# A change to a kernel

A Trainium2 kernel in raw Bass. Each change is traced through the code before it is run; then its result is given, and at the end why.

## The inputs

From the reference program:

~~~python
D_MODEL = 1024
BATCH = 1
SEQ = 256
DEPTH = 2
HEAD_DIM = 64
N_A_LAYERS = DEPTH // 2
N_B_LAYERS = DEPTH - N_A_LAYERS
MEM_LEN = 256
MEM_HEADS = 4
MEM_W = MEM_HEADS * HEAD_DIM
CONV_W = D_MODEL - MEM_W
CONV_K = 31
NSA_HEADS = (D_MODEL - MEM_W) // HEAD_DIM
NSA_W = NSA_HEADS * HEAD_DIM
NSA_KV_GROUPS = 2
HEADS_PER_GROUP = NSA_HEADS // NSA_KV_GROUPS
CMP_L = 32
CMP_STRIDE = 16
CMP_HID = 256
SEL_L = 64
N_SEL = 16
WIN = 512
Q_BLOCK = 128
D_FF = 4 * D_MODEL
KV_W = 6 * NSA_KV_GROUPS * HEAD_DIM
A_IN_W = 2 * CONV_W + MEM_W
B_IN_W = NSA_W + MEM_W + 3 * NSA_HEADS
DEPTH_2 = 1
SB_HEADS = 8
SB_HEAD_DIM = 64
MLA_HEADS = 8
QK_NOPE_DIM = 64
QK_ROPE_DIM = 32
V_HEAD_DIM = 64
Q_LORA_RANK = 256
KV_LORA_RANK = 128
SB_WIDTH = SB_HEADS * SB_HEAD_DIM
MLA_WIDTH = MLA_HEADS * V_HEAD_DIM
D_MIX = SB_WIDTH + MLA_WIDTH
IN_COLS = 3 * SB_WIDTH + Q_LORA_RANK + KV_LORA_RANK + QK_ROPE_DIM
D_FF_2 = 2816
CONV_WIDTH = 3
PLE_DIM = 256
ROPE_THETA = 10000.0
NORM_EPS = 1e-6
def setup_inputs(seed=0):
    out = dict(first_inputs(seed))
    for name, value in second_inputs(seed + 1).items():
        if name != "x":
            out[name + "_2"] = value
    return out
def setup_inputs(seed=0):
    import zlib
    import numpy as np
    out = dict(_drawn_inputs(seed))
    spreads = {}
    factors = {'mem_norm_g': 6.416,
     'mem_q_norm_g': 8.0,
     'mem_k_norm_g': 8.0,
     'a_b_glu': 8.0,
     'a_dw_b': 4.307,
     'a_ln_b': 8.0,
     'b_gate_b': 35.692,
     'b_q_norm_g': 6.946,
     'k_norm_g': 7.826,
     'cmp_pe_k': 8.0,
     'cmp_pe_v': 3.367,
     'g_q_lat_2': 8.0,
     'g_kv_lat_2': 3.636,
     'g_grp_sb_2': 12.443,
     'g_grp_mla_2': 11.003,
     'g_post_mix_2': 2.67,
     'conv_b_2': 8.0,
     'g_post_ffn_2': 2.979,
     'g_ple_gate_2': 7.978,
     'b_ple_gate_2': 64.0,
     'g_post_ple_2': 3.126}
    for name, (base, spread) in spreads.items():
        noise = np.random.default_rng([zlib.crc32(name.encode()), seed]).standard_normal(out[name].shape)
        drawn = base * np.exp(spread * noise) if base else spread * noise
        out[name] = __import__('jax').numpy.asarray(drawn.astype(out[name].dtype))
    for name, factor in factors.items():
        out[name] = (out[name] * factor).astype(out[name].dtype)
    return out
~~~

## The kernel

This version passes the check below. Parts that the changes do not touch are left out, as marked.

~~~python
import math
from contextlib import ExitStack
import numpy as np
import concourse.bass as bass
from concourse import mybir
F32 = mybir.dt.float32
F32R = mybir.dt.float32r
BF16 = mybir.dt.bfloat16
I32 = mybir.dt.int32
ALU = mybir.AluOpType
ACT = mybir.ActivationFunctionType
X_AXIS = mybir.AxisListType.X
SEQ = 256
KD = 8
TT = SEQ // 128
# ... lines 16 to 22 left out
SPLIT = 4
# ... lines 24 to 39 left out
    def add(name, rows, columns, width=256, first=0, column=0):
# ... lines 41 to 73 left out
WEIGHT_BLOCKS = weight_blocks()
NBLOCKS = len(WEIGHT_BLOCKS)
DIRECT = ("cmp_k", "cmp_v", "gates", "q_up", "kv_up", "ple")
# ... lines 77 to 87 left out
CONST_AT = {}
# ... lines 89 to 95 left out
        self.branch, self.tt, self.heads, self.outs = branch, tt, heads, outs
        self.group, self.first, self.last = group, first, last
        self.keys = SEQ if branch == "mem" else 128 * (tt + 1)
class GroupUnit:
    def __init__(self, tt, members):
        self.tt, self.members = tt, members
        self.keys = 128 * (tt + 1)
        self.heads = [(g, j, branch) for g, j in members for branch in range(2)]
class Burst:
# ... lines 105 to 112 stand in the diff
    for odd in range(2):
        n = len(units)
        units += [GroupUnit(0, [(0, odd), (0, 2 + odd)]), GroupUnit(0, [(0, 4 + odd), (1, odd)]),
                  GroupUnit(0, [(1, 2 + odd), (1, 4 + odd)])]
        bursts += [Burst(0, 0, odd, (n, n + 1), 0), Burst(0, 1, odd, (n + 1, n + 2), 2)]
    for g in range(2):
        for odd in range(2):
# ... lines 120 to 123 left out
NSA_UNITS, NSA_BURSTS = group_units()
def attention_units(kind):
    units = []
    def group(branch, tt, runs, base):
        for n, heads in enumerate(runs):
# ... lines 129 to 131 left out
        for tt in range(TT):
# ... lines 133 to 135 left out
    else:
        for tt in range(TT):
            step = 4 if tt == 0 else 2
# ... lines 139 to 154 left out
TOKEN_TILES = {"mem_kv0": (2, 4), "mem_kv1": (2, 4), "kv": (4, 6), "s_in": (8, 12)}
def psum_of(stage, t):
    first, end = TOKEN_TILES.get(stage, (0, 0))
    return (stage, t - t % 2) if first <= t < end else (stage, t)
def psum_tiles():
    out = []
    def linear(stage, n, first=0):
        out.extend((stage, t) for t in range(first, first + n) if psum_of(stage, t) == (stage, t))
# ... lines 163 to 230 left out
    linear("b_in", 1, 6)
    linear("kc", 1)
    out.append(("mem1", "T", 3))
    linear("gates", 1)
# ... lines 235 to 250 stand in the diff
    mlp("mlp1", "mlp_in1", "mlp_out1", MLP_CHUNKS, 1)
    normed("smix", "s_in", 14)
    linear("s_lat", 2)
# ... lines 254 to 294 left out
WEIGHT_TILES = []
# ... lines 296 to 299 left out
NTILES = len(WEIGHT_TILES)
WEIGHTS_OF = {tile: w for w, (_, _, tile) in enumerate(WEIGHT_TILES)}
DIRECT_LAST = {"q_up": ("q_up", 7), "kv_up": ("v_up", 1), "ple": ("ple", 7)}
# ... lines 303 to 310 stand in the diff
OUT = {name: n for n, name in enumerate(output_groups())}
OUT_BANK = {}
OUT_TURN = {}
# ... lines 314 to 316 left out
def build(nc, x_in, mem_in, p_in, pos_in, consts_in, weights_in, out):
    ctx = ExitStack()
    with ctx:
        def sb(name, shape, dt=F32):
            return ctx.enter_context(nc.sbuf_tensor(name, shape, dt))
        semaphores = {}
        def sem(name):
            if name not in semaphores:
                semaphores[name] = ctx.enter_context(nc.semaphore(name.replace(".", "_")))
            return semaphores[name]
# ... lines 327 to 331 left out
        with nc.sbuf_tensor("value_hi", [128, 2, 4, 192], F32R) as value_hi:
            pass
        act32 = sb("act32", [128, KD, SEQ])
        with nc.sbuf_tensor("sticks", [128, 8, 384], F32) as sticks:
            pass
        act_parts = sb("act_parts", [128, 2, KD, SEQ], F32R)
        act_hi, act_lo = (act_parts[:, part, :, :] for part in range(2))
        split_hi = sb("split_hi", [128, SPLIT, 1024], F32R)
        split_lo = sb("split_lo", [128, SPLIT, 1024], F32R)
        with nc.sbuf_tensor("mlp_parts", [128, 2, KD, SEQ], F32R) as mlp_parts:
            mlp_hi, mlp_lo = (mlp_parts[:, part, :, :] for part in range(2))
        with nc.sbuf_tensor("query_stack", [128, 12, SEQ], F32R) as query_stack:
# ... lines 344 to 348 left out
        with nc.sbuf_tensor("keep_hi", [128, 4, 384], F32R) as keep_hi:
# ... lines 350 to 352 left out
        with nc.sbuf_tensor("value_lo", [128, 2, 4, 192], F32R) as value_lo:
            pass
        with nc.sbuf_tensor("keep_lo", [128, 4, 384], F32R) as keep_lo:
            pass
        otok = sb("otok", [128, TT, 768])
        with nc.sbuf_tensor("decays", [128, 5, 384], F32) as decays:
            pass
        memk = sb("memk", [128, 2, 2, SEQ])
        memv = sb("memv", [128, 2, TT, 256])
        kd_hi = sb("kd_hi", [128, 2, 2, SEQ], F32R)
        vsw = sb("vsw", [128, TT, 256])
# ... lines 364 to 371 stand in the diff
        negmax = sb("negmax", [128, NSTAT])
        rowmax = sb("rowmax", [128, NSTAT])
        rowsum = sb("rowsum", [128, NSTAT])
        rowinv = sb("rowinv", [128, 16])
        with nc.sbuf_tensor("vbd_hi", [128, 2, 384], F32R) as vbd_hi:
            pass
        tmp = sb("tmp", [128, 2, 512])
        with nc.sbuf_tensor("cmppT_hi", [128, 4, 128], F32R) as cmppT_hi, nc.sbuf_tensor("cmppT_lo", [128, 4, 128], F32R) as cmppT_lo:
            pass
        tmp2 = sb("tmp2", [128, 2, 512])
        ident_b = sb("ident_b", [128, 128], BF16)
        cbias_b = sb("cbias_b", [128, 128], BF16)
        sbias_b = sb("sbias_b", [128, 384], BF16)
        cmpbias_b = sb("cmpbias_b", [128, 32], BF16)
        gate_tok = sb("gate_tok", [128, TT, 36])
        with nc.sbuf_tensor("hidden_parts", [128, 2, 2, KD, SEQ], F32R) as hidden_parts:
            hidden_hi, hidden_lo = (hidden_parts[:, part, :, :, :] for part in range(2))
        with nc.sbuf_tensor("pt_hi", [128, 512 * PT_RING], F32R) as pt_hi, \
                nc.sbuf_tensor("vbd_lo", [128, 2, 384], F32R) as vbd_lo, nc.sbuf_tensor("beside_vbd", [128, 256], F32), \
                nc.sbuf_tensor("pt_lo", [128, 512 * PT_RING], F32R) as pt_lo, nc.sbuf_tensor("kd_lo", [128, 1024], F32R) as kd_lo_:
            pass
        with nc.sbuf_tensor("gate_weights_hi", [128, KD * 36], F32R) as gate_weights_hi, \
                nc.sbuf_tensor("gate_weights_lo", [128, KD * 36], F32R) as gate_weights_lo:
            pass
        temps = sb("temps", [128, 4 * KD * SEQ])
# ... lines 397 to 400 left out
        tkv = hid[:, 6656:6656 + 544].rearrange("p (a t) -> p a t", a=2)
# ... lines 402 to 404 left out
        vbd = hid[:, 3072:3840].rearrange("p (g d) -> p g d", g=2)
        kcmp = hid[:, 3840:3872]
# ... lines 407 to 410 left out
        kd_lo = kd_lo_[:, :].rearrange("p (b g t) -> p b g t", b=2, g=2)
        pt_parts = [pt_hi, pt_lo]
        cmppT_parts = [cmppT_hi, cmppT_lo]
        vbd_parts = [vbd_hi, vbd_lo]
        gate_weights = [part[:, :].rearrange("p (k c) -> p k c", k=KD) for part in (gate_weights_hi, gate_weights_lo)]
        value_parts = [value_hi, value_lo]
# ... lines 417 to 437 left out
        def const(name, a=0, n=None):
            at, width = CONST_AT[name]
# ... lines 440 to 477 left out
        def bank(*tile):
            return banks[TILE[tile] % NPS]
# ... lines 480 to 485 left out
        def emptied(*tile):
            return sem(f"bank_emptied{TILE[tile] % NPS}")
        def wait_emptied(eng, *tile):
            eng.wait_ge(emptied(*tile), TILE[tile] // NPS + 1)
        def obank(name):
            return obanks[OUT_BANK[name]]
# ... lines 492 to 497 left out
        def flat(ap):
            return ap.rearrange("p a b -> p (a b)")
        def bcast(ap, n):
            return ap.unsqueeze(2).to_broadcast([ap.shape[0], ap.shape[1], n])
        def rows(ap, n):
            return ap.unsqueeze(1).to_broadcast([ap.shape[0], n, ap.shape[1]])
        RC = {"mem": 0, "mix0": 2, "mlp0": 4, "mix1": 6, "mlp1": 8, "smix": 10, "postmix": 12, "ffn": 14,
# ... lines 505 to 516 left out
        def _(sp_):
            def load(b):
                _, _, kts, _, width = WEIGHT_BLOCKS[b]
# ... lines 520 to 532 left out
        def _(pe):
# ... lines 534 to 541 left out
            def mm(dst, lhsT, rhs, start=True, stop=True):
                return nc.tensor.matmul(dst, lhsT, rhs, start=start, stop=stop)
            def ready(last):
                last.then_inc(sem("psum_ready"), 1)
            def product(dst, stationary, moving, start, stop):
                for n, (i, j) in enumerate(((0, 0), (0, 1), (1, 0))):
                    last = mm(dst, stationary[i], moving[j], start and n == 0, stop and n == 2)
                return last
            def split_tile(stage, t):
                w = WEIGHTS_OF[stage, t]
                low_ready(pe, w)
                kts = WEIGHT_BLOCKS[WEIGHT_TILES[w][0]][2]
# ... lines 554 to 558 left out
            def linear_halves(stage, first, count, parts, arriving=None):
                for t in range(first, first + count):
                    w, kts = split_tile(stage, t)
# ... lines 562 to 567 left out
            def linear(stage, first, count, act, arriving=None, arrivals=KD):
                for t in range(first, first + count):
                    w, kts = split_tile(stage, t)
                    dst = take(stage, t)
                    for k in range(kts):
                        if arriving is not None and t == first and k < arrivals:
                            pe.wait_ge(sem(arriving), k + 1)
                        last = product(dst[:, 0:SEQ], [part[:, k, :] for part in w], [part[:, k, :] for part in act],
                                       k == 0, k == kts - 1)
                    ready(last)
            def linear_tokens(stage, first, count, act):
                for t in range(first, first + count, 2):
# ... lines 580 to 582 left out
                    kts = WEIGHT_BLOCKS[WEIGHT_TILES[WEIGHTS_OF[stage, t]][0]][2]
# ... lines 584 to 632 left out
            def head_bcast(name):
                nt = HEAD_NORMS[name]
                wait_inverted(pe, name)
                for pair in range(nt // 2):
                    dst = take(f"{name}.bc", pair)
                    for k in (2 * pair, 2 * pair + 1):
                        for tt in range(TT):
                            c = RC[name] + tt * 2 * nt + 2 * k
                            at = (k % 2) * SEQ + 128 * tt
# ... lines 642 to 652 left out
            def scores(kind, u, n):
                dst = take(kind, "S", n)
                for i, h in enumerate(u.heads):
# ... lines 656 to 664 left out
                    if masked:
                        at = i * u.keys + 128 * u.tt
# ... lines 667 to 675 left out
            def outputs(kind, u, n):
                slot = (FIRST_UNIT[kind] + n) % 2
                wait_emptied(pe, kind, "T", n)
# ... lines 679 to 682 left out
                for i, h in enumerate(u.heads):
                    for k in range(nk):
# ... lines 685 to 688 left out
                        at = 64 * u.outs[i]
# ... lines 690 to 710 left out
            def group_scores(n):
                u = NSA_UNITS[n]
                dst = take("nsa", "S", n)
                tok = slice(128 * u.tt, 128 * u.tt + 128)
                width = 2 * u.keys
                for i, (g, j) in enumerate(u.members):
                    both = dst[:, width * i:width * i + width].rearrange("p (b k) -> p b k", b=2)
                    for part in (kd_hi, kd_lo):
                        mm(both, query_stack[:, 6 * g + j, tok], part[:, :, g, 0:u.keys], part is kd_hi, False)
                    last = mm(both[:, :, 128 * u.tt:128 * u.tt + 128], ident_b[:, :], rows(cbias_b[:, :], 2), False, True)
                ready(last)
# ... lines 722 to 736 stand in the diff
                for n in range(4):
                    last = transpose(dst[0:96, 128 * n:128 * n + 128], cmpp[:, n, :])
                ready(last)
            def group_transposed(n):
                pe.wait_ge(sem("nsa.scaled"), n + 1)
                dst = take("nsa", "T", n)
# ... lines 743 to 783 stand in the diff
                    if w + 2 < n:
# ... lines 785 to 797 stand in the diff
            def mlp(name, into, back, signal, sizes, per, act):
                for n in range(len(sizes) + 1):
                    if n == 0 and per == 2:
# ... lines 801 to 816 left out
            def block_ready(name, r=0):
                b = BLOCK_AT[name, r, 0]
                pe.wait_ge(sem(f"weights_in{b % RING}"), 16 * (b // RING + 1))
                _, _, kts, _, width = WEIGHT_BLOCKS[b]
# ... lines 821 to 830 left out
            pe.wait_ge(sem("mem.act"), 2)
# ... lines 832 to 888 left out
            def linear_beside_compress(t, n, half):
                dense, kts = split_tile("b_in", t)
# ... lines 891 to 1093 left out
        def _(act):
            own = [0]
            def settle(ins):
                own[0] += 1
                ins.then_inc(sem("scalar_step"), 1)
                act.wait_ge(sem("scalar_step"), own[0])
# ... lines 1100 to 1118 left out
            def pump(stage, t):
                split_high(act, WEIGHTS_OF[stage, t] + SPLIT)
            def high(dst, src, signal):
                copy(dst, src).then_inc(sem(signal), 1)
# ... lines 1123 to 1137 left out
                        wait_tile(act, kind, "T", n - 2)
# ... lines 1139 to 1272 left out
                wait_tile(act, "b_in", t)
# ... lines 1274 to 1281 left out
            def query_roots(name, src, done):
                c, n = RC[name], 4 if name == "mq" else 12
                for tt in range(TT):
                    at = c + n * tt + (6 if name == "nsa" and done == "qb" else 0)
# ... lines 1286 to 1292 left out
                    wait_tile(act, "mem1", "T", n - 2)
# ... lines 1294 to 1300 left out
            def memory_probs(n):
                wait_tile(act, "mem1", "T", n)
                if n >= 2:
                    act.wait_ge(sem("mem1.outputs"), n - 1)
                copy(probsT[:, n % 2, :], bank("mem1", "T", n)[:, :]).then_inc(emptied("mem1", "T", n), 1)
            for t in range(2):
                wait_tile(act, "b_in", t)
                do(sq[:, t, :], bank("b_in", t)[:, 0:SEQ], ACT.Square)
                copy(q[:, 6 + t, :], bank("b_in", t)[:, 0:SEQ], const("g_memq1")).then_inc(emptied("b_in", t), 1)
# ... lines 1310 to 1315 left out
            act.wait_ge(sem("query_eps"), 1)
# ... lines 1317 to 1325 left out
            copy(flat(cmph[:, 0, :, :]), bank("cmp_k", 0)[:, 0:64]).then_inc(emptied("cmp_k", 0), 1)
# ... lines 1327 to 1332 left out
            copy(smalls[:, 32:44], bank("qa.stat", 0)[:, 0:12]).then_inc(emptied("qa.stat", 0), 1)
# ... lines 1334 to 1336 left out
            do(flat(cmph[:, 0, :, :]), flat(cmph[:, 0, :, :]), ACT.Gelu_apprx_tanh).then_inc(sem("hidden_k"), 1)
            query_tile(6)
            wait_tile(act, "cmp_v", 0)
            do(flat(cmph[:, 1, :, :]), bank("cmp_v", 0)[:, 0:64], ACT.Gelu_apprx_tanh).then_inc(emptied("cmp_v", 0), 1)
# ... lines 1341 to 1344 left out
            query_roots("nsa", smalls[:, 32:44], "qa").then_inc(sem("qa.root"), 1)
            memory_probs(3)
            for t in (4, 5):
                pump("b_in", t)
            wait_tile(act, "kc.norm", 0)
# ... lines 1350 to 1365 stand in the diff
                if n >= 3:
                    wait_tile(act, "nsa", "T", n - 3)
                ps = bank("nsa", "S", n)
# ... lines 1369 to 1375 left out
                last.then_inc(emptied("nsa", "S", n), 1)
            def group_high_probs(n):
                wait_tile(act, "nsa", "T", n)
                if n >= PT_RING:
                    act.wait_ge(sem("nsa.outputs"), sum(burst.covered[0] <= n - PT_RING for burst in NSA_BURSTS))
                slot = n % PT_RING
                high(pt_parts[0][:, 512 * slot:512 * slot + 512], bank("nsa", "T", n)[:, :], "nsa.high_probs")
            def group_high_outputs(burst):
                act.wait_ge(sem("nsa.outputs"), NSA_BURSTS.index(burst) + 1)
                high(act_hi[:, 3 * burst.g:3 * burst.g + 3, 128 * burst.tt:128 * burst.tt + 128],
                     obank(("nsa", burst.tt, burst.g))[:, 0:384].rearrange("p (j t) -> p j t", j=3), "nsa.high_outputs")
            for w in range(len(NSA_UNITS) + 4):
                if w < len(NSA_UNITS):
# ... lines 1389 to 1394 stand in the diff
                    act.wait_ge(sem("cmp.centered"), 1)
                    do(flat(cmpp), flat(cmpp), ACT.Exp).then_inc(sem("cmp.probs"), 1)
                if w == CMP_TRANSPOSED + 1:
# ... lines 1398 to 1404 stand in the diff
                pump("s_in", t)
            for t in range(0, 4, 2):
                token_pair("s_in", 8 + t, sbv[:, :, 128 * t:128 * t + 256], "smix")
# ... lines 1408 to 1414 left out
            do(flat(sq[:, 0:2, :]), flat(lat[:, 0:2, :]), ACT.Square).then_inc(sem("qlat.squares"), 1)
# ... lines 1416 to 1433 left out
            def stick_logs(heads):
                act.wait_ge(sem("scalar_step"), own[0])
# ... lines 1436 to 1502 left out
                    wait_tile(act, "up", 2 * c + i)
# ... lines 1504 to 1556 left out
            def tt_(dst, a, b, op):
                return nc.gpsimd.tensor_tensor(dst, a, b, op)
# ... lines 1559 to 1572 left out
            wait_tile(pool, "kv", 0)
# ... lines 1574 to 1581 left out
        def _(dve):
            own = [0]
            def step(ins):
                own[0] += 1
                ins.then_inc(sem("vector_step"), 1)
            def settle(ins=None):
                if ins is not None:
                    step(ins)
                dve.wait_ge(sem("vector_step"), own[0])
            def tt_(dst, a, b, op):
                return nc.vector.tensor_tensor(dst, a, b, op)
            def ts(dst, a, s, op, s2=None, op2=None):
                if op2 is None:
                    return nc.vector.tensor_scalar(dst, a, s, None, op)
                return nc.vector.tensor_scalar(dst, a, s, s2, op, op2)
            def stt(dst, a, s, b, op0, op1):
                return nc.vector.scalar_tensor_tensor(out=dst, in0=a, scalar=s, in1=b, op0=op0, op1=op1)
            inversions, sums = [0], [0]
            def invert(name, n):
                wait_emptied(dve, f"{name}.stat", 0)
                c = RC[name]
                assert inverted[inversions[0]] == name
                inversions[0] += 1
                nc.vector.reciprocal(rc[:, c:c + n], smalls[:, c:c + n]).then_inc(sem("inverted"), 1)
# ... lines 1606 to 1608 left out
            def pump(stage, t):
                split_low(dve, "vector", WEIGHTS_OF[stage, t] + SPLIT)
            def low(dst_, src, high_, signal):
                tt_(dst_, src, high_.bitcast(F32), ALU.subtract).then_inc(sem(signal), 1)
# ... lines 1613 to 1663 left out
                        wait_tile(dve, kind, "S", w)
# ... lines 1665 to 1670 left out
                        wait_tile(dve, kind, "T", w - 1)
                        nc.vector.tensor_copy(probsT[:, slot, 0:n], bank(kind, "T", w - 1)[:, 0:n])\
# ... lines 1673 to 1822 left out
            for c in range(CONV_TILES):
                dve.wait_ge(sem("mixed0.high"), c + 1)
# ... lines 1825 to 1861 left out
            for t in range(4):
                dst = tkv[:, t, 0:SEQ] if t < 2 else ksraw[:, t - 2, :]
                scaled(("kv", t), dst, bank("kv", t)[:, 0:SEQ], rb[:, :])
                if t >= 2:
                    pump("kv", t)
                for k in (2 * t, 2 * t + 1):
                    low_of_x(k, act_hi, act_lo, "g_mix1", "queries")
# ... lines 1869 to 1876 stand in the diff
                    for par in range(2):
                        for half in range(2):
                            pe_ = const(f"pe_{n}", 16 * par + 8 * half, 8)[64 * g:64 * g + 64, :]
# ... lines 1880 to 1898 stand in the diff
                dve.wait_ge(sem("nsa.high_queries"), t - 1)
                for i in range(2):
                    h, half = 2 * (t - 2) + i, slice(64 * i, 64 * i + 64)
                    stt(query_stack[64:128, h, :], bank("b_in", t)[half, 0:SEQ], const("g_bq")[half, :],
                        query_stack[0:64, h, :].bitcast(F32), ALU.mult, ALU.subtract)\
                        .then_inc(emptied("b_in", t) if i else sem("nsa.queries"), 1)
                if t < 4:
                    pump("b_in", t)
            def memory_maximum(n):
# ... lines 1908 to 1910 left out
                wait_tile(dve, "mem1", "S", n)
                settle(nc.vector.reduce_max(rowmax[:, c:c + 2], bank("mem1", "S", n)[:, :].rearrange("p (h k) -> p h k", h=2), X_AXIS))
                stt(negmax[:, c:c + 2], rowmax[:, c:c + 2], -1.0, rc[:, f:f + 3:2], ALU.mult, ALU.mult).then_inc(sem("negmax"), 1)
            def memory_scaled(n):
                c = STAT_COL["mem1", n]
                wait_emptied(dve, "mem1", "S", n)
                inv = rowinv[:, 2 * (n % 2):2 * (n % 2) + 2]
                settle(nc.vector.reciprocal(inv, rowsum[:, c:c + 2]))
                for i in range(2):
                    part = probs[:, n % 2, 256 * i:256 * i + 256]
                    last = ts(part, part, inv[:, i:i + 1], ALU.mult)
                last.then_inc(sem("mem1.scaled"), 1)
# ... lines 1923 to 1927 left out
            def query_factors(name, first, width, stride):
                c = RC[name] + first
                view = slice(c, c + TT * stride)
                src, dst = (part[:, view].rearrange("p (t h) -> p t h", t=TT)[:, :, 0:width] for part in (smalls, rc))
                settle(nc.vector.reciprocal(dst, src))
            query_tile(2)
            wait_emptied(dve, "mq.stat", 0)
# ... lines 1935 to 1942 stand in the diff
            query_tile(4)
            memory_maximum(2)
            memory_scaled(2)
            query_tile(5)
            dve.wait_ge(sem("gates.high_weights"), 1)
# ... lines 1948 to 1952 left out
            for c in range(2):
                wait_emptied(dve, "cmp_v", 0)
                for g in range(2):
                    last = nc.vector.tensor_copy(cmph6[:, c, g, :, :], rows(cmph[:, 1, c, 16 * g:16 * g + 16], 6))
            last.then_inc(sem("cmph6"), 1)
            dve.wait_ge(sem("qa.root"), 1)
            query_factors("nsa", 0, 6, 12)
# ... lines 1960 to 1967 stand in the diff
                last = stt(gate_tok[:, tt, :], bank("gates", 0)[:, 36 * tt:36 * tt + 36], rc[:, c:c + 1], const("b_gate"),
                           ALU.mult, ALU.add)
            settle(last)
# ... lines 1971 to 1978 stand in the diff
                    bcast(const("headblock")[0:96, :], 64), ALU.mult).then_inc(sem("vbd"), 1)
            dve.wait_ge(sem("vbd"), 2)
# ... lines 1981 to 2003 stand in the diff
            def compressed_scaled():
                dve.wait_ge(sem("cmp.probs"), 1)
                settle(nc.vector.reduce_sum(csum, cp, X_AXIS))
                settle(ts(csum, csum, 1e-30, ALU.max))
                settle(nc.vector.reciprocal(csum, csum))
                gates_all = flat(gate_tok[:, :, :]).rearrange("p (h b) -> p h b", b=3)
                settle(tt_(csum, csum, gates_all[:, :, 0], ALU.mult))
                tt_(cp, cp, bcast(csum, 16), ALU.mult).then_inc(sem("cmp.scaled"), 1)
            def low_compressed_probs():
                dve.wait_ge(sem("nsa.high_cmp_probs"), 1)
                tt_(flat(cmppT_parts[1][0:96, :, :]), bank("cmp.T", 0)[0:96, :],
                    flat(cmppT_parts[0][0:96, :, :]).bitcast(F32), ALU.subtract).then_inc(emptied("cmp.T", 0), 1)
            def low_memory_outputs():
                for tt in range(TT):
                    dve.wait_ge(sem("mem1.high"), tt + 1)
                    part = slice(128 * tt, 128 * tt + 128)
                    group = ("mem1", "mem", tt, 0)
                    tt_(act_lo[:, 6:8, part], obank(group)[:, 0:256].rearrange("p (a t) -> p a t", a=2),
                        act_hi[:, 6:8, part].bitcast(F32), ALU.subtract).then_inc(out_emptied(group), 1)
            def group_maximum(n):
                u = NSA_UNITS[n]
                c, m = STAT_COL["nsa", n], len(u.heads)
                wait_tile(dve, "nsa", "S", n)
                settle(nc.vector.reduce_max(rowmax[:, c:c + m], bank("nsa", "S", n)[:, :].rearrange("p (s k) -> p s k", k=u.keys),
                                            X_AXIS, negate=True))
                f, one = first_head(u)
                tt_(*(part[:, c:c + m].rearrange("p (h b) -> p h b", b=2) for part in (negmax, rowmax)),
                    bcast(rc[:, RC["nsa"] + 12 * u.tt + f:RC["nsa"] + 12 * u.tt + f + one:2], 2), ALU.mult).then_inc(sem("negmax"), 1)
# ... lines 2032 to 2034 left out
            def group_scaled(n):
                u = NSA_UNITS[n]
                c, m = STAT_COL["nsa", n], len(u.heads)
                wait_emptied(dve, "nsa", "S", n)
# ... lines 2039 to 2048 left out
            def group_low_probs(n):
                dve.wait_ge(sem("nsa.high_probs"), n + 1)
                part = slice(512 * (n % PT_RING), 512 * (n % PT_RING) + 512)
                tt_(pt_parts[1][:, part], bank("nsa", "T", n)[:, :], pt_parts[0][:, part].bitcast(F32), ALU.subtract)\
                    .then_inc(emptied("nsa", "T", n), 1)
            def group_low_outputs(n, burst):
                dve.wait_ge(sem("nsa.high_outputs"), n + 1)
                part = slice(3 * burst.g, 3 * burst.g + 3), slice(128 * burst.tt, 128 * burst.tt + 128)
                group = ("nsa", burst.tt, burst.g)
# ... lines 2058 to 2075 stand in the diff
                    group_low_probs(w - 2)
# ... lines 2077 to 2083 stand in the diff
            for t in range(4):
                wait_tile(dve, "s_in", t)
                stt(q[:, t, :], bank("s_in", t)[:, 0:SEQ], QK_SCALE, rb[:, :], ALU.mult, ALU.mult)\
# ... lines 2087 to 2108 left out
            ts(sin_arg, ang, SIN_LIMIT, ALU.min, -SIN_LIMIT, ALU.max).then_inc(sem("angles"), 1)
# ... lines 2110 to 2167 left out
                nc.vector.tensor_copy(osb[:, pair, :], obank(("sb", pair))[:, 0:SEQ]).then_inc(out_emptied(("sb", pair)), 1)
# ... lines 2169 to 2269 left out
                dve.sem_inc(emptied("up", 2 * c), 1)
# ... lines 2271 to 2284 left out
                            ins.then_inc(emptied("up", 2 * c + 1) if i else sem("ffn.gate"), 1)
# ... lines 2286 to 2341 left out
def _pack_weights(i):
# ... lines 2343 to 2347 left out
    kv = i["w_kv"]
    part = [kv[:, 128 * n:128 * n + 128] for n in range(6)]
    b = i["b_w_in"][0]
    s = i["w_in_2"][0]
    up = i["w_up_2"][0]
# ... lines 2353 to 2371 left out
    for n, (name, r0, kts, c0, width) in enumerate(WEIGHT_BLOCKS):
        block = full[name][128 * r0:128 * (r0 + kts), c0:c0 + width]
        step = width if name in DIRECT else 128
# ... lines 2375 to 2377 left out
def _pack_consts(i):
    import numpy as _np
    out = _np.zeros((128, NCONST), _np.float32)
    def put(name, a):
        a = _np.asarray(a)
        at, width = CONST_AT[name]
# ... lines 2384 to 2439 left out
def kernel(**inputs):
# ... lines 2441 to 2451 left out
    args = [nc.dram_tensor(n, a.shape, _mybir.dt.from_np(a.dtype), kind="ExternalInput").ap() for n, a in arrays.items()]
    args.append(nc.dram_tensor("out_0", [128, KD * SEQ], _mybir.dt.float32, kind="ExternalOutput").ap())
# ... lines 2454 to 2457 left out
~~~

## The check

Each version is built for the chip and then run in the instruction-level simulator with its race detector on. The run must end, and the outputs must be finite and agree with the reference within bounds. A version can fail by a data race, a semaphore race, a deadlock, NaN or inf, wrong values, a read of memory that it has not written, or a refusal by the build. The simulator fills memory that was never written with NaN and refuses most reads of bytes that still belong to an earlier tile.

## Change 1, to the kernel above

~~~diff
--- before.py
+++ after.py
@@ -105,8 +105,10 @@
     def __init__(self, tt, g, odd, covered, skipped):
         self.tt, self.g, self.odd, self.covered, self.skipped = tt, g, odd, covered, skipped
         self.first, self.last = odd == 0, odd == 1
+        self.whole = tt == 0
+        self.by_unit = tt == 1 and g == 1 and odd == 1
+        self.outputs_at = covered[-1] + (4 if self.whole or self.by_unit else 5)
 PT_RING = 6
-CMP_SCORES = 1
 CMP_TRANSPOSED = 5
 def group_units():
     units, bursts = [], []
@@ -235,16 +237,14 @@
     linear("kc.norm", 1)
     linear("b_in", 1, 7)
     linear("vc", 1)
-    out.append(("nsa", "S", 0))
     linear("qb.stat", 1)
-    out.append(("nsa", "S", 1))
+    out.extend(("nsa", "S", n) for n in range(2))
+    linear("cmp.S", 2)
     n = len(NSA_UNITS)
     for w in range(n):
         if w + 2 < n:
             out.append(("nsa", "S", w + 2))
         out.append(("nsa", "T", w))
-        if w == CMP_SCORES:
-            linear("cmp.S", 2)
         if w == CMP_TRANSPOSED:
             linear("cmp.T", 1)
     linear("out1", 8)
@@ -303,8 +303,9 @@
 def low_part_engines():
     out = []
     for w, (_, _, (stage, t)) in enumerate(WEIGHT_TILES):
+        ahead_of_out1 = stage == "out1" and t < SPLIT
         beside_conv = w >= SPLIT and (stage in ("a_in", "mem_kv0", "mem_kv1") or (stage == "out0" and t < SPLIT))
-        out.append("gpsimd" if beside_conv or (w >= SPLIT and w % 4 == 1 and stage != "up") else "vector")
+        out.append("gpsimd" if ahead_of_out1 or beside_conv or (w >= SPLIT and w % 4 == 1 and stage != "up") else "vector")
     return out
 LOW_ENGINE = low_part_engines()
 LOW_COUNT = [LOW_ENGINE[:w + 1].count(LOW_ENGINE[w]) for w in range(NTILES)]
@@ -364,8 +365,7 @@
         smalls = sb("smalls", [128, 80])
         rc = sb("rc", [128, 80])
         query_eps = sb("query_eps", [128, TT])
-        kcmp_hi = sb("kcmp_hi", [128, 32], F32R)
-        kcmp_lo = sb("kcmp_lo", [128, 32], F32R)
+        kcmp_parts = sb("kcmp_parts", [128, 2, 32], F32R)
         rb = sb("rb", [128, SEQ])
         square_sum = sb("square_sum", [128, SEQ])
         unused_roots = sb("unused_roots", [128, 16])
@@ -722,15 +722,15 @@
             def compressed_scores():
                 pe.wait_ge(sem("kcmp"), 1)
                 pe.wait_ge(sem("cmpbias"), 1)
+                for t in range(2, KD):
+                    wait_emptied(pe, "b_in", t)
                 for tt in range(TT):
                     dst = take("cmp.S", tt)
+                    both = dst[:, 0:384].rearrange("p (h b n) -> p h b n", h=12, b=2)
                     for h in range(12):
-                        own = dst[:, 16 * h:16 * h + 16]
-                        for part in (kcmp_hi, kcmp_lo):
-                            mm(own, query_stack[:, h, 128 * tt:128 * tt + 128],
-                               part[:, 16 * (h // 6):16 * (h // 6) + 16], part is kcmp_hi, False)
-                        last = mm(own, ident_b[:, :], cmpbias_b[:, 16 * tt:16 * tt + 16], False, True)
-                    ready(last)
+                        mm(both[:, h, :, :], query_stack[:, h, 128 * tt:128 * tt + 128],
+                           kcmp_parts[:, :, 16 * (h // 6):16 * (h // 6) + 16], True, False)
+                    ready(mm(both[:, :, 0, :], ident_b[:, :], rows(cmpbias_b[:, 16 * tt:16 * tt + 16], 12), False, True))
             def compressed_transposed():
                 pe.wait_ge(sem("cmp.scaled"), 1)
                 dst = take("cmp.T", 0)
@@ -743,41 +743,50 @@
                 for i in range(4):
                     last = transpose(dst[:, 128 * i:128 * i + 128], probs[:, n % 3, 128 * i:128 * i + 128])
                 ready(last)
-            def group_outputs(burst):
+            def begin_outputs(burst):
                 group = ("nsa", burst.tt, burst.g)
-                dst = obank(group)[:, 0:384].rearrange("p (j t) -> p j t", j=3)
                 if burst.first:
                     own_obank(group)
-                for n in burst.covered:
+                return obank(group)[:, 0:384].rearrange("p (j t) -> p j t", j=3)
+            def compressed_outputs(burst):
+                dst = begin_outputs(burst)
+                pe.wait_ge(sem("nsa.compressed_values"), 1)
+                wait_emptied(pe, "cmp.T", 0)
+                for j in range(3):
+                    product(dst[:, j, :], [part[0:96, burst.g, 128 * j:128 * j + 128] for part in vbd_parts],
+                            [part[0:96, 2 * burst.tt + burst.g, :] for part in cmppT_parts], False, False)
+            def group_outputs(burst, branches, unit=None):
+                dst = begin_outputs(burst)
+                for n in burst.covered if unit is None else burst.covered[unit:unit + 1]:
                     wait_emptied(pe, "nsa", "T", n)
                 blocks = [part.rearrange("p (b t) -> p b t", t=128) for part in pt_parts]
                 first = 4 * (burst.covered[0] % PT_RING)
                 kts = burst.tt + 1
-                if burst.last:
-                    pe.wait_ge(sem("nsa.compressed_values"), 1)
-                    wait_emptied(pe, "cmp.T", 0)
-                    for j in range(3):
-                        product(dst[:, j, :], [part[0:96, burst.g, 128 * j:128 * j + 128] for part in vbd_parts],
-                                [part[0:96, 2 * burst.tt + burst.g, :] for part in cmppT_parts], False, False)
-                for branch in range(2):
+                for branch in branches:
                     for k in range(kts):
                         if burst.tt == 0:
                             at, stride = first + burst.skipped + branch, 2
                         else:
                             at, stride = first + 2 * branch + k, 4
-                        last = product(dst, [part[:, k, 2 * branch + burst.g, 64 * burst.odd:64 * burst.odd + 128]
-                                             for part in value_parts],
-                                       [part[:, at:at + 2 * stride + 1:stride, :] for part in blocks],
+                        heads = slice(at, at + 2 * stride + 1, stride)
+                        if unit is not None:
+                            at += unit * stride
+                            heads = slice(at, at + 1)
+                        own_dst = dst if unit is None else dst[:, unit:unit + 1, :]
+                        last = product(own_dst, [part[:, k, 2 * branch + burst.g, 64 * burst.odd:64 * burst.odd + 128]
+                                                 for part in value_parts],
+                                       [part[:, heads, :] for part in blocks],
                                        burst.first and branch == 0 and k == 0, burst.last and branch == 1 and k == kts - 1)
-                last.then_inc(sem("nsa.outputs"), 1)
+                if branch == 1 and unit in (None, 2):
+                    last.then_inc(sem("nsa.outputs"), 1)
             def group_attention():
                 n = len(NSA_UNITS)
                 pe.wait_ge(sem("nsa.keys"), 4)
-                pe.wait_ge(sem("nsa.queries"), 2)
-                group_scores(0)
                 pe.wait_ge(sem("nsa.queries"), 6)
                 query_heads_stat("qb", 5, 3)
+                group_scores(0)
                 group_scores(1)
+                compressed_scores()
                 pe.wait_ge(sem("nsa.values"), 2)
                 pe.wait_ge(sem("nsa.zeros"), 2)
                 for w in range(n + 3):
@@ -785,13 +794,18 @@
                         group_scores(w + 2)
                     if w < n:
                         group_transposed(w)
-                    if w == CMP_SCORES:
-                        compressed_scores()
                     if w == CMP_TRANSPOSED:
                         compressed_transposed()
                     for burst in NSA_BURSTS:
-                        if burst.covered[-1] == w - 3:
-                            group_outputs(burst)
+                        end = burst.covered[-1]
+                        if burst.last and w == end + (3 if burst.whole else 2):
+                            compressed_outputs(burst)
+                        if burst.by_unit and end - 2 <= w - 3 <= end:
+                            group_outputs(burst, (0, 1), w - 3 - (end - 2))
+                        elif burst.whole and w == end + 3:
+                            group_outputs(burst, (0, 1))
+                        elif not burst.whole and not burst.by_unit and end + 3 <= w <= end + 4:
+                            group_outputs(burst, (w - end - 3,))
             projected = (act_hi, act_lo)
             def chunk_of(n):
                 return [part[:, n % 2, :, :] for part in (hidden_hi, hidden_lo)]
@@ -1350,16 +1364,14 @@
             do(krms[:, 32:64], bank("kc.norm", 0)[:, 0:32], ACT.Sqrt, const("eps6"), 1.0 / 64)\
                 .then_inc(emptied("kc.norm", 0), 1)
             query_tile(7)
-            act.wait_ge(sem("vbd"), 2)
-            high(vbd_parts[0][0:96, :, :], vbd[0:96, :, :], "nsa.high_compressed_values")
+            act.wait_ge(sem("mem1.outputs"), 4)
+            for tt in range(TT):
+                high(act_hi[:, 6:8, 128 * tt:128 * tt + 128],
+                     obank(("mem1", "mem", tt, 0))[:, 0:256].rearrange("p (a t) -> p a t", a=2), "mem1.high")
             wait_tile(act, "qb.stat", 0)
             query_roots("nsa", bank("qb.stat", 0), "qb").then_inc(emptied("qb.stat", 0), 1)
             act.wait_ge(sem("gates.negated"), 1)
             do(flat(gate_tok[:, :, :]), flat(gate_tok[:, :, :]), ACT.Exp).then_inc(sem("gates.exp"), 1)
-            act.wait_ge(sem("mem1.outputs"), 4)
-            for tt in range(TT):
-                high(act_hi[:, 6:8, 128 * tt:128 * tt + 128],
-                     obank(("mem1", "mem", tt, 0))[:, 0:256].rearrange("p (a t) -> p a t", a=2), "mem1.high")
             def group_exponentials(n):
                 u = NSA_UNITS[n]
                 act.wait_ge(sem("negmax"), FIRST_UNIT["nsa"] + n + 1)
@@ -1389,6 +1401,9 @@
                     group_exponentials(w)
                 if 2 <= w < len(NSA_UNITS) + 2:
                     group_high_probs(w - 2)
+                if w == 1:
+                    act.wait_ge(sem("vbd"), 2)
+                    high(vbd_parts[0][0:96, :, :], vbd[0:96, :, :], "nsa.high_compressed_values")
                 if w in (2, 3):
                     pump("b_in", 4 + w)
                 if w == CMP_TRANSPOSED - 2:
@@ -1398,7 +1413,7 @@
                     wait_tile(act, "cmp.T", 0)
                     high(flat(cmppT_parts[0][0:96, :, :]), bank("cmp.T", 0)[0:96, :], "nsa.high_cmp_probs")
                 for burst in NSA_BURSTS:
-                    if burst.last and burst.covered[-1] == w - 4:
+                    if burst.last and burst.outputs_at == w:
                         group_high_outputs(burst)
             mlp(1, "smix", act_hi, "g_smix", "s_in")
             for t in range(2, 8):
@@ -1869,8 +1884,10 @@
             wait_tile(dve, "kv", 4)
             for t in (4, 5):
                 pump("kv", t)
-            dve.wait_ge(sem("tkv.padded"), 1)
-            for a, n in enumerate("kv"):
+            invert("ks", 8)
+            c = RC["mix1"]
+            stt(query_eps[:, :], smalls[:, c:c + TT], 64e-6, smalls[:, c:c + TT], ALU.mult, ALU.mult).then_inc(sem("query_eps"), 1)
+            def compress_windows(a, n):
                 wait_emptied(dve, "kv", a)
                 for g in range(2):
                     src = tkv[64 * g:64 * g + 64, a, :].rearrange("p (n s) -> p s n", s=16)
@@ -1880,19 +1897,18 @@
                             last = tt_(windows[64 * par:64 * par + 64, a, 8 * half:8 * half + 8, 16 * g:16 * g + 16],
                                        src[:, par:16:2, half:half + 16], bcast(pe_, 16), ALU.add)
                 last.then_inc(sem(f"windows_{n}"), 1)
-            invert("ks", 8)
-            c = RC["mix1"]
-            stt(query_eps[:, :], smalls[:, c:c + TT], 64e-6, smalls[:, c:c + TT], ALU.mult, ALU.mult).then_inc(sem("query_eps"), 1)
+            dve.wait_ge(sem("tkv.padded"), 1)
+            compress_windows(0, "k")
             values = vsw[:, :, :].rearrange("p k (b d) -> p k b d", b=4)
             for n, at in enumerate((0, 128)):
                 dve.wait_ge(sem("nsa.high_values"), n + 1)
                 low(value_parts[1][:, :, :, at:at + 64], values, value_parts[0][:, :, :, at:at + 64], "nsa.values")
-            for t in range(2):
-                pump("b_in", t)
             wait_tile(dve, "ks.bc", 0)
             for br in range(2):
                 stt(ksraw[:, br, :], ksraw[:, br, :], const("g_k", 1 + br, 1), bank("ks.bc", 0)[:, 256 * br:256 * br + 256],
                     ALU.mult, ALU.mult).then_inc(sem("nsa.normed_keys"), 1)
+            for t in range(2):
+                pump("b_in", t)
             dve.wait_ge(sem("nsa.normed_keys"), 2)
             dve.sem_inc(emptied("ks.bc", 0), 1)
             def query_tile(t):
@@ -1935,8 +1951,9 @@
             query_factors("mq", 0, 4, 4)
             memory_maximum(0)
             memory_maximum(1)
+            memory_scaled(0)
+            compress_windows(1, "v")
             low_keys(0)
-            memory_scaled(0)
             query_tile(3)
             low_keys(1)
             memory_scaled(1)
@@ -1960,8 +1977,8 @@
             wait_emptied(dve, "kc.norm", 0)
             settle(nc.vector.reciprocal(krms[:, 64:96], krms[:, 32:64]))
             settle(stt(kcmp, kraw, const("g_k", 0, 1), krms[:, 64:96], ALU.mult, ALU.mult))
-            settle(nc.vector.tensor_copy(kcmp_hi[:, :], kcmp))
-            low(kcmp_lo[:, :], kcmp, kcmp_hi[:, :], "kcmp")
+            settle(nc.vector.tensor_copy(kcmp_parts[:, 0, :], kcmp))
+            low(kcmp_parts[:, 1, :], kcmp, kcmp_parts[:, 0, :], "kcmp")
             wait_tile(dve, "gates", 0)
             for tt in range(TT):
                 c = RC["mix1"] + tt
@@ -1971,8 +1988,6 @@
             dve.sem_inc(emptied("gates", 0), 1)
             ts(flat(gate_tok[:, :, :]), flat(gate_tok[:, :, :]), -1.0, ALU.mult, 80.0, ALU.min).then_inc(sem("gates.negated"), 1)
             query_tile(7)
-            for t in (4, 5):
-                pump("b_in", t)
             wait_tile(dve, "vc", 0)
             for g in range(2):
                 tt_(vbd[0:96, g, :].rearrange("p (h d) -> p h d", h=6), rows(bank("vc", 0)[0:96, 64 * g:64 * g + 64], 6),
@@ -1981,23 +1996,23 @@
             dve.sem_inc(emptied("vc", 0), 1)
             wait_emptied(dve, "qb.stat", 0)
             query_factors("nsa", 6, 6, 12)
-            dve.wait_ge(sem("gates.exp"), 1)
-            settle(ts(flat(gate_tok[:, :, :]), flat(gate_tok[:, :, :]), 1.0, ALU.add))
-            settle(nc.vector.reciprocal(flat(gate_tok[:, :, :]), flat(gate_tok[:, :, :])))
-            dve.wait_ge(sem("nsa.high_compressed_values"), 1)
-            low(vbd_parts[1][0:96, :, :], vbd[0:96, :, :], vbd_parts[0][0:96, :, :], "nsa.compressed_values")
             cmax, csum = smalls[:, 0:24], smalls[:, 32:56]
             cs = flat(cmps).rearrange("p (h k) -> p h k", k=16)
             cp = flat(cmpp).rearrange("p (h k) -> p h k", k=16)
             def compressed_centered():
                 for tt in range(TT):
                     wait_tile(dve, "cmp.S", tt)
+                    both = bank("cmp.S", tt)[:, 0:384].rearrange("p (h b n) -> p h b n", h=12, b=2)
+                    own_heads = cs[:, 12 * tt:12 * tt + 12, :]
+                    step(nc.vector.tensor_copy(own_heads, both[:, :, 1, :]))
+                    settle()
+                    tt_(own_heads, own_heads, both[:, :, 0, :], ALU.add).then_inc(emptied("cmp.S", tt), 1)
+                for tt in range(TT):
+                    own_heads = cs[:, 12 * tt:12 * tt + 12, :]
                     f = RC["nsa"] + 12 * tt
-                    step(tt_(cs[:, 12 * tt:12 * tt + 12, :], bank("cmp.S", tt)[:, 0:192].rearrange("p (h k) -> p h k", k=16),
-                             bcast(rc[:, f:f + 12], 16), ALU.mult))
+                    wait_emptied(dve, "cmp.S", tt)
+                    step(tt_(own_heads, own_heads, bcast(rc[:, f:f + 12], 16), ALU.mult))
                 settle()
-                for tt in range(TT):
-                    dve.sem_inc(emptied("cmp.S", tt), 1)
                 settle(nc.vector.reduce_max(cmax, cs, X_AXIS))
                 settle(ts(cmax, cmax, -1e15, ALU.max))
                 tt_(cp, cs, bcast(cmax, 16), ALU.subtract).then_inc(sem("cmp.centered"), 1)
@@ -2058,18 +2073,21 @@
                 tt_(act_lo[:, part[0], part[1]], obank(group)[:, 0:384].rearrange("p (j t) -> p j t", j=3),
                     act_hi[:, part[0], part[1]].bitcast(F32), ALU.subtract).then_inc(out_emptied(group), 1)
             group_maximum(0)
+            group_maximum(1)
+            low_memory_outputs()
+            dve.wait_ge(sem("gates.exp"), 1)
+            settle(ts(flat(gate_tok[:, :, :]), flat(gate_tok[:, :, :]), 1.0, ALU.add))
+            settle(nc.vector.reciprocal(flat(gate_tok[:, :, :]), flat(gate_tok[:, :, :])))
+            compressed_centered()
             finished = [burst for burst in NSA_BURSTS if burst.last]
             for w in range(len(NSA_UNITS) + 4):
-                if w + 1 < len(NSA_UNITS):
+                if 1 <= w < len(NSA_UNITS) - 1:
                     group_maximum(w + 1)
                 if w < len(NSA_UNITS):
                     group_scaled(w)
-                if w == 0:
-                    low_memory_outputs()
-                if w in (2, 3):
-                    pump("b_in", 4 + w)
-                if w == CMP_SCORES + 1:
-                    compressed_centered()
+                if w == 1:
+                    dve.wait_ge(sem("nsa.high_compressed_values"), 1)
+                    low(vbd_parts[1][0:96, :, :], vbd[0:96, :, :], vbd_parts[0][0:96, :, :], "nsa.compressed_values")
                 if w == CMP_TRANSPOSED - 1:
                     compressed_scaled()
                 if 2 <= w < len(NSA_UNITS) + 2:
@@ -2077,7 +2095,7 @@
                 if w == CMP_TRANSPOSED + 1:
                     low_compressed_probs()
                 for n, burst in enumerate(finished):
-                    if burst.covered[-1] == w - 4:
+                    if burst.outputs_at == w:
                         group_low_outputs(n, burst)
             mlp(1, act_hi, act_lo, "g_smix", "smix")
             norm_of("smix", "s_in")
~~~

### Trace

1. Hunks in order.
- Burst gains `whole`, `by_unit`, `outputs_at`; `CMP_SCORES` goes.
- `psum_tiles`: S 0, S 1 and cmp.S 0, 1 now follow qb.stat, ahead of S 2.
- `low_part_engines`: out1 tiles 0..3 go to gpsimd.
- `kcmp_hi`, `kcmp_lo` become `kcmp_parts` [128, 2, 32] F32R, the same bytes.
- `compressed_scores`: per head one matmul of 32 columns, then one bias matmul over 12 heads.
- `group_outputs` is divided by branch or unit; `compressed_outputs` is separate; the TensorE loop is re-timed.
- ScalarE: mem1.high moves earlier, the vbd high part moves to w == 1, and high outputs use `outputs_at`.
- VectorE: windows are split by k and v, b_in pumps move or go, kcmp writes are renamed, gates and vbd low move, and `compressed_centered` reads two halves and runs before the loop.

2. PSUM order. The list is b_in 7, vc, qb.stat, S0, S1, cmp.S0, cmp.S1, S2, T0, S3, T1. TensorE issues `query_heads_stat("qb", 5, 3)`, `group_scores(0)`, `group_scores(1)`, `compressed_scores()`, then at w=0 S2 and T0, and at w=1 S3 and T1. The two orders agree from qb.stat on. NPS stands in omitted lines, so which bank each tile reuses is not established.

3. Is any engine cycle created before the loop? VectorE runs maximum(0), maximum(1), `low_memory_outputs` (waits mem1.high 1, 2), waits gates.exp, then centers. ScalarE issues mem1.high after mem1.outputs 4, then qb roots, then gates.exp after gates.negated, which VectorE signals before query_tile(7). TensorE needs kcmp, cmpbias, the b_in empties and nsa.queries for cmp.S, and VectorE supplies its part before `group_maximum(0)`. At w=1 ScalarE waits vbd 2, signalled much earlier, and VectorE waits nsa.high_compressed_values after scaled(1). ScalarE reaches that copy after exponentials(1), which needs negmax from maximum(1), already issued. No cycle closes here.

4. Are the low query halves present at cmp.S? VectorE's query_tile sends its i=0 increment to nsa.queries and its i=1 increment to `emptied("b_in", t)`. TensorE now has `for t in range(2, KD): wait_emptied(pe, "b_in", t)`, so t = 2..7, heads 0..11, are covered.

5. Shapes in `compressed_scores`. `both` is columns 0..383 as (h, b, n): head h owns 32h..32h+31, with hi scores at 32h..32h+15 and lo scores at 32h+16..32h+31. The moving operand `kcmp_parts[:, :, 16*(h//6):...]` is [128, 2, 16], 32 columns, equal to the destination. The bias moving operand is [128, 12, 16] and the destination `both[:, :, 0, :]` is [128, 12, 16] with head step 32. 384 fp32 is 1536 bytes, inside one bank. The kcmp hi part is written to `kcmp_parts[:, 0, :]` and settled; the lo part follows into index 1 and signals kcmp, so both are written before the read.

6. Do the start flags keep the sums? The score matmul reads `kcmp_parts[...], True, False`, so start is true for every h. The bias matmul has start False. The Trainium skill's PSUM page says that a first matmul clears the has_written bits of the whole 2 KiB bank over the quadrants it writes, leaving data, and that a matmul without it overwrites where the bit is clear.
- h=0: bits cleared, columns 0..31 written and set.
- h=1: all bits of the bank cleared, 0..31 among them; 32..63 set.
- h=5: only 160..191 set.
- h=11: only 352..383 set.
The output has 128 token partitions, so every quadrant is cleared each time.

7. The bias matmul then writes columns 32h..32h+15 for h=0..11. For h=11 columns 352..367 have the bit set, so bias is added to the hi score. For h=0..10 the bit is clear, so the bias replaces the hi score. The lo columns keep their data. This holds for tt=0 and tt=1. In the earlier version each head ran hi, lo, bias before the next head's start, so the later clearing cost nothing. Here it comes between score and bias.

8. Does VectorE repair it? It copies `both[:, :, 1, :]` to cs and adds `both[:, :, 0, :]`. For 11 of 12 heads the sum is bias plus q times the rounding remainder of kcmp. The main q·kcmp term is gone. The factors, maximum, Exp and sum follow on that, so unmasked compressed keys get nearly equal probability. The values are finite: masked entries keep the bias and `ts(cmax, cmax, -1e15, ALU.max)` stands. The result is scaled by the gate, goes through vbd into the nsa output, and on into out1.

9. Hazards in the new centering. The copy into cs is followed by `settle()` before the add reads it. The add has one PSUM input, which the VectorE limit permits. The second loop waits on `emptied("cmp.S", tt)`, which the add itself increments on completion, so the factor multiply is ordered after it. The last multiply is settled before reduce_max.

10. Attention outputs. Start stays only at `burst.first and branch == 0 and k == 0`, over the full dst. For a tt=1 first burst ending at e, branch 0 goes at w=e+3 and branch 1 at e+4. Its odd partner ends at e+3, so its compressed part goes at e+5, after the start. The by_unit burst ends at n-1: units 0, 1, 2 go at w=n, n+1, n+2, the loop's last trip; compressed goes at w=n+1 with start False into bits already set. The increment falls on unit 2 only, one per burst. `outputs_at` is end+4 = n+3, the last trip of the n+4 loops. By their start flags and trips, these sums hold.

11. Ring reuse: high_probs(s+6) is at ScalarE trip s+8, and branch 1 of units s..s+2 is at TensorE trip s+6, so the wait can be met.

12. Pumps. VectorE drops b_in 4..7, and `ahead_of_out1` assigns out1 0..3 to gpsimd. The gpsimd loop is in omitted lines; b_in 4..7 plus SPLIT fits out1 0..3, yet its ordering cannot be checked. The users of windows_v and any overlay under the moved `compress_windows(1, "v")` are also omitted.

13. Weighing. The bias overwrite is certain on every schedule, since matmuls complete in program order. Unseen lines leave small room for a race or a hang. The forecast is finite but wrong outputs, from compressed scores lost for eleven of twelve heads.

Verdict before the run: it gives wrong values (chance of passing: 5 in 100).

### Result

The version failed with a data race.

~~~text
RaceCondition: Single-core race (core 0)
WRITE(kd_lo) without proper synchronization with prior op READ(temps) which is DVE instruction #597, but this WRITE is only synchronized with DVE instructions through #594.
Prior Instruction I-11401 : DVE TensorTensor wait:S[bank_emptied3]>=20 out=[dt.float32@temps_set+1536:[[8192, 64], [32, 8], [1, 16]]] in=[dt.float32@temps_set+6928:[[8192, 64], [2, 8], [16, 16]], dt.float32@consts_set+600:[[2290, 64], [1, 8], [0, 16]]] op=AluOpType.add 
Current Instruction I-11410 : DVE TensorTensor wait:S[nsa_high_keys]>=1 out=[dt.float32r@kd_lo_set:[[1024, 64], [512, 2], [1, 256]]] in=[dt.float32@temps_set+6144:[[8192, 64], [1, 512]], dt.float32@kd_hi_set:[[1024, 64], [512, 2], [1, 256]]] op=AluOpType.subtract  update:S[nsa_keys]++1
  Fil
~~~

## Why change 1 failed

Another version passed the same check. Against the failing version:

~~~diff
--- before.py
+++ after.py
@@ -729,7 +729,7 @@
                     both = dst[:, 0:384].rearrange("p (h b n) -> p h b n", h=12, b=2)
                     for h in range(12):
                         mm(both[:, h, :, :], query_stack[:, h, 128 * tt:128 * tt + 128],
-                           kcmp_parts[:, :, 16 * (h // 6):16 * (h // 6) + 16], True, False)
+                           kcmp_parts[:, :, 16 * (h // 6):16 * (h // 6) + 16], h == 0, False)
                     ready(mm(both[:, :, 0, :], ident_b[:, :], rows(cmpbias_b[:, 16 * tt:16 * tt + 16], 12), False, True))
             def compressed_transposed():
                 pe.wait_ge(sem("cmp.scaled"), 1)
@@ -776,7 +776,7 @@
                         last = product(own_dst, [part[:, k, 2 * branch + burst.g, 64 * burst.odd:64 * burst.odd + 128]
                                                  for part in value_parts],
                                        [part[:, heads, :] for part in blocks],
-                                       burst.first and branch == 0 and k == 0, burst.last and branch == 1 and k == kts - 1)
+                                       burst.first and branch == 0 and k == 0, burst.last and branch == 1 and k == kts - 1 and unit in (None, 2))
                 if branch == 1 and unit in (None, 2):
                     last.then_inc(sem("nsa.outputs"), 1)
             def group_attention():
@@ -1953,6 +1953,7 @@
             memory_maximum(1)
             memory_scaled(0)
             compress_windows(1, "v")
+            dve.wait_ge(sem("windows_v"), 1)
             low_keys(0)
             query_tile(3)
             low_keys(1)
~~~

The message names two VectorE instructions. The read starts at `temps` element 6928 = 6656 + 272, which is `tkv` row a=1 in `compress_windows(1, "v")`. With steps `[2, 8]`, `[16, 16]` it reaches 6928 + 14 + 240 = 7182.

The write is the `kd_lo` part of `low_keys`. The closed `with` before `temps` reserves 3072 + 768 + 256 + 3072 = 7168 words ahead of `kd_lo`, and `temps` reuses that space. `kd_lo` therefore begins at 7168, and the tail of `tkv`, up to 7199, lies under its first 32 words.

The change puts `compress_windows(1, "v")` straight before `low_keys(0)`. The last settled instruction is likely the reciprocal of `memory_scaled(0)`, #594. Two multiplies follow, and the first window read is #597. Only `windows_v` marks the reads' end, and VectorE does not wait on it.

Earlier, both windows stood before `dve.wait_ge(sem("nsa.normed_keys"), 2)`, which VectorE's own later instructions feed. The added `dve.wait_ge(sem("windows_v"), 1)` restores a real order.

The deciding rule, that issue order on VectorE does not order a write after an earlier read, comes from the message. The Trainium skill's VectorE page measures stale same-engine read-after-write, not this write-after-read, so harm on a chip is unclear.

The trace in hindsight. Step 12 reached the place and left it: "any overlay under the moved `compress_windows(1, "v")` are also omitted". Much of that overlay is printed: `tkv = hid[:, 6656:6656 + 544]`, the sizes of `pt_hi`, `vbd_lo`, `beside_vbd`, `pt_lo` and `kd_lo_`, `PT_RING = 6`, and `temps` allocated after they are released. Taking `hid` as the view of `temps`, the sum 7168 against the end 7200 shows the overlap. The diff shows `low_keys(0)` directly after the moved reads, with no `settle` between.

Step 13 ranked the wrong values first and left only "small room for a race"; the race comes earlier in the kernel.

Steps 5 to 8, on `True, False`, agree with the skill's PSUM rule. That fault is likely real, but the run stopped before showing it. The passing version lacks it: `h == 0` clears the bank once, so the bias adds to every head.

To carry over. When a block that reads a scratch view is moved next to a write on the same engine, add up the offsets of the tensors overlaid on that scratch, and find a completion wait between the last read and the first overlapping write.
